# A change to a kernel

A Trainium2 kernel in Tile. Each change is traced through the code before it is run; then its result is given, and at the end why.

## The inputs

From the reference program:

~~~python
D_MODEL = 1024
BATCH = 1
SEQ = 1024
DEPTH = 1
CHUNK = 64
N_ATTN_HEADS = 8
HEAD_DIM = 64
ATTN_WIDTH = N_ATTN_HEADS * HEAD_DIM
CONV_GROUPS = 8
CONV_WIDTH_CH = 512
CONV_K = 3
Q_BLOCK = 128
FFN_HIDDEN = int(math.ceil(8 * D_MODEL / 3 / 256) * 256)
RMS_EPS = 1e-6
_COLS = [ATTN_WIDTH, ATTN_WIDTH, ATTN_WIDTH, N_ATTN_HEADS,
         CONV_WIDTH_CH, CONV_WIDTH_CH, CONV_WIDTH_CH,
         D_MODEL, D_MODEL]
IN_COLS = sum(_COLS)
_SPLITS = list(np.cumsum(_COLS)[:-1])
kernel_name = "hybrid_shortconv_fox_sandwich_block"
_drawn_inputs = setup_inputs
def setup_inputs(seed: int = 0) -> dict:
    key = jax.random.key(seed)
    ks = jax.random.split(key, 12)
    f32 = jnp.float32
    def nrm(k, shape, fan_in):
        return jax.random.normal(k, shape, f32) * (fan_in ** -0.5)
    def gain(k):
        return 1.0 + 0.05 * jax.random.normal(k, (DEPTH, D_MODEL), f32)
    return {
        "x": jax.random.normal(ks[0], (BATCH, SEQ, D_MODEL), f32),
        "norm_mix_pre": gain(ks[1]),
        "norm_mix_post": gain(ks[2]),
        "w_in": nrm(ks[3], (DEPTH, D_MODEL, IN_COLS), D_MODEL),
        "b_f": 2.0 + 0.5 * jax.random.normal(ks[4], (DEPTH, N_ATTN_HEADS), f32),
        "conv_w": nrm(ks[5], (DEPTH, CONV_K, CONV_WIDTH_CH), CONV_K),
        "w_branch": nrm(ks[6], (DEPTH, 2, ATTN_WIDTH, D_MODEL), ATTN_WIDTH),
        "w_out": nrm(ks[7], (DEPTH, D_MODEL, D_MODEL), D_MODEL),
        "norm_ffn_pre": gain(ks[8]),
        "norm_ffn_post": gain(ks[9]),
        "w_gate_up": nrm(ks[10], (DEPTH, D_MODEL, 2 * FFN_HIDDEN), D_MODEL),
        "w_down": nrm(ks[11], (DEPTH, FFN_HIDDEN, D_MODEL), FFN_HIDDEN),
    }
def setup_inputs(seed=0):
    import zlib
    import numpy as np
    out = dict(_drawn_inputs(seed))
    spreads = {}
    factors = {}
    for name, (base, spread) in spreads.items():
        noise = np.random.default_rng([zlib.crc32(name.encode()), seed]).standard_normal(out[name].shape)
        drawn = base * np.exp(spread * noise) if base else spread * noise
        out[name] = __import__('jax').numpy.asarray(drawn.astype(out[name].dtype))
    for name, factor in factors.items():
        out[name] = (out[name] * factor).astype(out[name].dtype)
    return out
~~~

## The kernel

This version passes the check below. Parts that the changes do not touch are left out, as marked.

~~~python
from collections import defaultdict, deque
from contextlib import ExitStack
from types import SimpleNamespace
import concourse.bass as bass
import concourse.tile as tile
from concourse import mybir
from concourse.masks import make_identity, make_upper_triangular
from concourse._compat import with_exitstack
F32 = mybir.dt.float32
F32R = mybir.dt.float32r
AF = mybir.ActivationFunctionType
ALU = mybir.AluOpType
PSUM = bass.MemoryType.PSUM
DRAM = bass.MemoryType.DRAM
P = 128
S = 1024
D = 1024
KT = D // P
ST = S // P
NC = 512
# ... lines 21 to 23 left out
FH = 2816
NF = FH // P
# ... lines 26 to 35 left out
NPRE = 11
B11, B21, B22, T1, T2, T3, T4 = range(7)
A11, A12, A22, S2, S3, S4, S1 = range(7)
# ... lines 39 to 55 left out
):
    n1, n2 = slice(0, NC), slice(NC, S)
    engines = ("tensor", "vector", "scalar", "gpsimd", "sync")
    strict = [()]
    class InOrder:
        def __init__(self, name):
            self.name, self.engine = name, getattr(bass_nc, name)
# ... lines 63 to 79 left out
    def pool(name, bufs=1, side="left", space=None):
        kw = dict(name=name, bufs=bufs)
        if space is not DRAM:
            kw["reuse_waits"] = "tile"
        if space is not None:
            kw["space"] = space
        else:
            kw["side"] = side
        stack = ExitStack()
        ctx.callback(stack.close)
        return stack.enter_context(tc.tile_pool(**kw)), stack.close
    def f32(ap):
        return ap.bitcast(F32)
    def add(o, a, b):
        nc.vector.tensor_tensor(o, a, b, op=ALU.add)
    def sub(o, a, b):
        nc.vector.tensor_tensor(o, a, b, op=ALU.subtract)
    def mul(o, a, b):
        nc.vector.tensor_tensor(o, a, b, op=ALU.mult)
    def pinned(call, *names):
        was, strict[0] = strict[0], names
        call()
        strict[0] = was
    def ahead(call, by=80):
        with tc.high_priority(offset=by):
            call()
    def copy(o, a):
        nc.scalar.activation(o, a, AF.Copy)
    def split(hi, lo, src):
        copy(hi, src)
        sub(lo, src, f32(hi))
    def mm3(ps, a, b, start, stop, **kw):
        ah, al = a
        bh, bl = b
        nc.tensor.matmul(ps, ah, bh, start=start, stop=False, **kw)
        nc.tensor.matmul(ps, ah, bl, start=False, stop=False, **kw)
        nc.tensor.matmul(ps, al, bh, start=False, stop=stop, **kw)
    cpool, _ = pool("const")
    stat, _ = pool("stat", 4, side="right")
    stat.tile([P, 56], F32, name="pad", bufs=1)
    dpool, _ = pool("dram", space=DRAM)
# ... lines 121 to 125 left out
    a_dram = {
# ... lines 127 to 129 left out
    pre_dram = [dpool.tile([2, P, NC], F32, name=f"pre_dram{f}") for f in range(NPRE)]
# ... lines 131 to 144 left out
    def bcast_row(row, p, by=None, **kw):
# ... lines 146 to 150 left out
    def rms_scale(ssq, rest=None, tile_=st_tile, w=1):
        return rms_finish(*rms_root(ssq, rest, tile_, w), tile_, w)
    def rms_root(ssq, rest=None, tile_=st_tile, w=1):
# ... lines 154 to 161 left out
    def rms_finish(va, sq, tile_=st_tile, w=1):
        r0 = tile_("r0", w)
        nc.vector.reciprocal(r0, sq)
        t0, r1 = (tile_(n, w) for n in ("t0", "r1"))
# ... lines 166 to 170 left out
        nc.vector.scalar_tensor_tensor(r1, t0, 1.5, r0, op0=ALU.add, op1=ALU.mult)
        return r1
    zp, z_close = pool("z", side="right")
    def z_tile(name, dt=F32, w=S):
        return zp.tile([P, S], dt, tag="z", name=name, bufs=2)[:, :w]
    h_pool, h_close = pool("h1", side="right")
    def h_pair(name, shape):
        return [h_pool.tile(shape, F32R, name=f"{name}{t}") for t in "hl"]
# ... lines 179 to 187 left out
    ah, ah_close = pool("ah")
# ... lines 189 to 203 left out
    strict[0] = engines
    ap.tile([P, D], F32, tag="hn", name="room", bufs=2)
    xq = deque([load_x(0)])
    for _ in range(4):
# ... lines 208 to 219 left out
    xq.append(load_x(2))
# ... lines 221 to 226 left out
    for _ in range(33):
        nc.tensor.transpose(spin[:, 0, :], ident, ident)
    def split_wv(k, halves="hl"):
        wr = wrs[k].rearrange("p (n c) -> p n c", n=2)
        if "h" in halves:
            copy(wvh[:, k], wr)
        if "l" in halves:
            sub(wvl[:, k], wr, f32(wvh[:, k]))
    def norm_sum(st):
        xt = xq.popleft()
# ... lines 237 to 240 left out
    def norm_rest(st, xt, hn, rs):
        for c in (n1, n2) if st < 2 else (slice(0, D),):
# ... lines 243 to 245 left out
        if st + 3 < ST:
            xq.append(load_x(st + 3))
# ... lines 248 to 251 left out
    hraw = ah.tile([P, KT, NC], F32, name="hraw")
# ... lines 253 to 258 left out
    def upper(st, tps):
        ss = slice(st * P, (st + 1) * P)
        ops = [tuple(t[:, :, ss] for t in b) for b in (hB11, hB21)]
        def rest():
            for q in range(2):
                copy(hraw[:, 4 * q : 4 * q + 4, ss], tps[q])
        return ops, rest
    def turn(st, hn):
        sl = st % 4
        ss = slice(sl * P, (sl + 1) * P)
        tps = [turned(hn, q) for q in range(2)]
        if st < 4:
            ops, rest = upper(st, tps)
            for op, tp in zip(ops, tps):
                split(*op, tp)
            return ops, rest
        b12, b12h, b12l = (
            vf_tile(dt=dt)[:, :NC].rearrange("p (a b) -> p a b", b=P) for dt in (F32, F32R, F32R)
        )
        split(b12h, b12l, tps[0])
        bot = [t[:, :, ss] for t in hB22]
        split(*bot, tps[1])
        copy(b12, tps[0])
        def rest():
            t12, t34 = (
                z_tile(n).rearrange("p (t k s) -> p t k s", t=2, k=4) for n in ("t12", "t34")
            )
            sub(t12[:, 0], b12, hraw[:, 0:4, ss])
            sub(t12[:, 1], tps[1], t12[:, 0])
            sub(t34[:, 0], tps[1], b12)
            sub(t34[:, 1], hraw[:, 4:8, ss], t12[:, 1])
            split(*(t[:, :, :, ss] for t in hT12), t12)
            split(*(t[:, :, :, ss] for t in hT34), t34)
        return [(b12h, b12l), bot], rest
    def w0_tiles():
        return [
            w0.tile([P, KT, P], dt, tag=n, name=n, bufs=1)
            for n, dt in (("r0", F32), ("h0", F32R), ("l0", F32R))
        ]
    PASSES = dict(hh=(0, wvh), lh=(1, wvh), hl=(0, wvl))
    def v_bank():
        return psa.tile([P, 2, NC], F32, tag="pv", name="pv", bufs=2)
    def v_mm(pv, ops, k, which, start=False, stop=False):
        half, w = PASSES[which]
        for n in range(2):
            nc.tensor.matmul(
                pv[:, n, :HV], ops[k // 4][half][:, k % 4, :], w[:, k, n, :],
                start=start, stop=stop,
            )
    def v_out(st, pv):
        vs = av.tile([P, VF + 8], F32, tag="vs", name="vs", bufs=2)[:, :VF]
        copy(vs.rearrange("p (n c) -> p n c", n=2), pv[:, :, :HV])
        nc.gpsimd.dma_start(v_dram[st * P : (st + 1) * P, :], vs[:, :AW])
        return lambda: add(ff[:, st, :], vs[:, AW:VF], bf)
    def v_tile(st, ops, first=None):
        pv = v_bank()
        for k in range(KT):
            src = ops[k // 4]
            for n in range(2):
                mm3(
# ... lines 319 to 324 left out
        if first is not None:
            first()
        v_out(st, pv)()
    def high(op, tp):
        copy(op[0], tp)
    def low(op, tp):
        sub(op[1], tp, f32(op[0]))
    def norm_halves():
        xt = xq.popleft()
        hn = ap.tile([P, D], F32, tag="hn", name="hn", bufs=2)
        sa, sb, rest, neg = (st_tile(n) for n in ("ssq", "nm", "nm", "nm"))
        nc.scalar.activation(hn[:, n1], xt[:, n1], AF.Square, accum_out=sa)
        nc.vector.tensor_tensor_reduce(
            hn[:, n2], xt[:, n2], xt[:, n2], 1.0, 0.0, op0=ALU.mult, op1=ALU.add,
            accum_out=sb,
        )
        nc.vector.tensor_scalar(rest, sb, 1.0 / D, EPS, op0=ALU.mult, op1=ALU.add)
        nc.vector.tensor_scalar(neg, sb, -0.5 / D, -0.5 * EPS, op0=ALU.mult, op1=ALU.add)
        return xt, hn, rms_scale(sa, (rest, neg))
# ... lines 344 to 367 left out
    for k in range(2):
        v0(k, "hh", start=k == 0)
    v0(0, "hl")
    for k in range(2):
        v0(k, "lh")
    v0(1, "hl")
    for k in (2, 3):
        v0(k, "hh")
        v0(k, "lh")
    v0(4, "hh")
    tp1 = [turned(hn1, q) for q in range(2)]
    v0(4, "lh")
    for k in (5, 6, 7):
        for which in ("hh", "lh"):
            v0(k, which)
    v0(2, "hl")
    op1, rest1 = upper(1, tp1)
    for k in (3, 4):
        split_wv(k, "l")
        v0(k, "hl")
# ... lines 388 to 397 left out
    for which in ("hh", "lh", "hl"):
        for k in range(4):
            v1(k, which, start=which == "hh" and k == 0)
    v0(5, "hl")
    for which in ("hh", "lh"):
# ... lines 403 to 405 left out
    hn = norm(2)
    three = norm_sum(3)
    three = norm_rest(3, *three[:2], rms_scale(three[2]))
    cur = turn(2, hn)
    for k in (6, 7):
        v0(k, "hl", stop=k == 7)
    ff0 = v_out(0, pv0)
    rest1()
    for k in range(4, KT):
        v1(k, "hl", stop=k == 7)
    hn = three
    ff1 = v_out(1, pv1)
    ff0()
    ff1()
    sub(mask, tri, ident)
    nc.vector.tensor_scalar(mask, mask, BIG, None, op0=ALU.mult)
    strict[0] = ("vector", "scalar")
    for st in range(2, ST):
        ops, rest = cur
        if st < 4:
            rest()
        if st + 1 < ST:
            cur = turn(st + 1, hn)
        if st + 2 < ST:
            hn = norm(st + 2)
        if st == 3:
            pinned(
                lambda: nc.sync.dma_start(cw, conv_w[0].rearrange("t (c p) -> p t c", p=P)),
                "sync",
            )
        if st + 3 == ST:
            ax_close()
            w0, w0_close = pool("w0", side="right")
            r0, h0, l0 = w0_tiles()
            nc.sync.dma_start(r0, win[:, C_Q : C_Q + P].rearrange("(k p) m -> p k m", p=P))
            split(h0, l0, r0)
        if st + 1 == ST:
            strict[0] = ("vector", "scalar")
        v_tile(st, ops, rest if st + 1 == ST else None)
        if 4 <= st < ST - 1:
            rest()
        if st > 2:
            strict[0] = ()
    ah_close()
    av_close()
    ap_close()
    psa_close()
    wpool, _ = pool("w")
    def flat(t):
        return t.rearrange("p a b -> p (a b)")
    def kblk(t):
        return t.rearrange("p (a b) -> p a b", b=P)
    def wtile(tag, bufs, dt=F32, shape=(P, KT, P)):
        return wpool.tile(list(shape), dt, tag=tag, name=tag, bufs=bufs)
    def raw_t():
        return wtile("raw", 3)
    def hi_t():
        return wtile("hi", 4, F32R)
    def lo_t():
        return wtile("lo", 3, F32R)
    def s4_t():
        return wtile("s4", 1, F32, (P, 4, P))
    def s4h_t():
        return wtile("s4h", 2, F32R, (P, 4, P))
    def s4l_t():
        return wtile("s4l", 2, F32R, (P, 4, P))
    def kmaj(src):
        return src.rearrange("(k p) m -> p k m", p=P)
    LO, UP = slice(0, 4), slice(4, 8)
    def prep_first(src1, there=None):
        if there is None:
            r1 = raw_t()
            nc.sync.dma_start(r1, kmaj(src1))
            h1, l1 = hi_t(), lo_t()
            split(h1, l1, r1)
# ... lines 481 to 487 stand in the diff
        sx = wtile("sx", 1)
        s2, s3 = sx[:, LO], sx[:, UP]
        (pinned if behind else lambda call, _: call())(lambda: sub(s3, a11, a21), "vector")
        s1 = a21
        add(s1, a21, a22)
        sub(s2, s1, a11)
        hx, lx = hi_t(), lo_t()
# ... lines 495 to 509 stand in the diff
    def prep_rest_alone(src1, src2):
        r1 = raw_t()
        nc.sync.dma_start(r1, kmaj(src1))
        return prep_rest(src2, r1, True)
    def bank(psp, name):
        return psp.tile([P, NC], F32, tag="mm", name=name)
    def prod(ps, w, b, first):
        (ah, al), (bh, bl) = w, b
        kw = {} if first else dict(skip_group_check=True)
        for k in range(4):
            mm3(
                ps,
                (ah[:, k, :], al[:, k, :]),
                (bh[:, k, :], bl[:, k, :]),
                first and k == 0,
                k == 3,
                **kw,
            )
    def t_(tmp, name):
        return tmp.tile([P, NC], F32, tag=name, name=name)
    def strassen_firsts(ws, hb, psp, tmp):
        b1s = [bank(psp, "b1") for _ in ws]
        p1s = [t_(tmp, "c21") for _ in ws]
        for w, b1, p1 in zip(ws, b1s, p1s):
            prod(b1, w["A11"], hb[B11], True)
            copy(p1, b1)
        for w, b1 in zip(ws, b1s):
            prod(b1, w["A12"], hb[B21], False)
        return list(zip(b1s, p1s))
    def strassen(w, hb, psp, tmp, p1=None, mid=None):
        b1 = None
        if p1 is None:
            b1 = bank(psp, "b1")
            prod(b1, w["A11"], hb[B11], True)
            p1 = t_(tmp, "c21")
            copy(p1, b1)
        b2, b3 = bank(psp, "b2"), bank(psp, "b3")
        prod(b2, w["S2"], hb[T2], True)
        c12 = t_(tmp, "c12")
        add(c12, p1, b2)
        prod(b3, w["S1"], hb[T1], True)
        c22 = t_(tmp, "c22")
        add(c22, p1, b3)
        if b1 is not None:
            prod(b1, w["A12"], hb[B21], False)
        prod(b2, w["S3"], hb[T3], False)
        add(c22, c22, b2)
        if mid is not None:
            mid()
        prod(b3, w["S4"], hb[B22], False)
        add(c12, c12, b3)
        prod(b2, w["A22"], hb[T4], False)
        c21 = p1
        add(c21, p1, b2)
        return b1, c12, c21, c22
    class Pairs:
        def __init__(self, srcs, prep=None):
            self.srcs = deque(srcs)
            self.q = deque()
            self.prep = prep or prep_pair
        def more(self):
            if self.srcs and len(self.q) < 2:
                self.q.append(self.prep(*self.srcs.popleft()))
        def get(self, more=True):
            while more and len(self.q) < 2 and self.srcs:
                self.more()
            return self.q.popleft()
    t0_, t0_close = pool("att0")
    pp, pp_close = pool("p", 2)
    pst, pst_close = pool("pst", space=PSUM)
    psm, psm_close = pool("psm", 6, space=PSUM)
    def wcols(c0):
        return win[:, c0 : c0 + P]
    jobs = [("qk", j, C_Q + j * P, C_K + j * P) for j in range(4)]
    for m in (0, 2):
        for i in (m, m + 1):
            jobs.append(("z", i, C_GC + i * P, C_HC + i * P))
        jobs.append(("gb", m, C_GB + m * P, C_GB + (m + 1) * P))
    jobs += [("gate", d, C_GATE_C + d * P, C_GATE_A + d * P) for d in range(8)]
    pairs = Pairs([(wcols(a), wcols(b)) for _, _, a, b in jobs[2:]])
    def forget_sums():
        tmp = s4_t().rearrange("p a b -> p (a b)").rearrange("p (n s h) -> n p s h", n=8, s=ST)
# ... lines 592 to 604 left out
        sub(d1, ea, d1)
        ru = ft("ru")
        nc.vector.reciprocal(ru, u1)
        mul(d1, d1, ru)
# ... lines 609 to 616 left out
    def forget_store(logf, pre):
        cps = bank(psm, "cps")[:, : ST * H].rearrange("p (s h) -> p s h", s=ST)
# ... lines 619 to 621 left out
        copy(cs_, cps.rearrange("p s h -> p h s"))
        return cs_
    def forget_turn(cs_):
        ctp = bank(psm, "ctp")[:, :P]
        nc.tensor.transpose(ctp[: H * ST, :], cs_.rearrange("p h s -> p (h s)"), ident)
        cT = t0_.tile([H * ST, P], F32, tag="cT", name="cT")
        copy(cT, ctp[: H * ST, :])
# ... lines 629 to 637 left out
    def k_load(j):
        kl = flat(lo_t()) if j % 2 else z_tile("kl", F32R)
        nc.sync.dma_start(f32(kl), qk_dram[j][1])
        qks[j] = [None, kl]
    def q_load(j):
        qks[j][0] = flat(raw_t()) if j else z_tile("q0")
        nc.sync.dma_start(qks[j][0], qk_dram[j][0])
    def qk_tiles(j):
        stacks[j] = flat(hi_t()), flat(lo_t()), flat(hi_t()), qks[j][1]
    def split_q(j, c):
        qq, (qh, ql, _, _) = qks[j][0], stacks[j]
# ... lines 649 to 652 left out
    def split_k(j, c):
        _, _, kh, kl = stacks[j]
        copy(kh[:, c], f32(kl[:, c]))
        if c.stop == S:
            return lambda: sub(kl, f32(kl), f32(kh))
    def load_v(j):
        if j:
            t = t1.tile([P, ST, P], F32, tag="v", name="v", bufs=2)
        else:
            t = z_tile("v0").rearrange("p (s c) -> p s c", c=P)
# ... lines 663 to 666 left out
    def qk(j, i):
# ... lines 668 to 670 left out
        sps = [pss.tile([P, 2, NC], F32, tag="S", name="sp", bufs=2) for _ in range(1 + wide)]
        parts = [(0, n // 2), (n // 2, n)] if wide else [(0, n)]
        qi = slice(i * P, (i + 1) * P)
        for b, (k0, k1) in enumerate(parts):
            for x, (q_, k_) in enumerate(((qh, kh), (qh, kl), (ql, kh))):
                for e in range(2):
                    r = slice(e * HD, (e + 1) * HD)
# ... lines 678 to 695 left out
    def p_tile(t, e):
        if (t, e) not in ps_:
            if t == 1:
                ps_[t, e] = flat(wtile("sx", 1) if e else raw_t())
# ... lines 700 to 730 left out
    def turn_bank(t, e, half, engine, at_=None):
# ... lines 732 to 735 left out
        if (t, e) not in ptTs:
            ptTs[t, e] = (
                t1.tile([P, ST, P], F32, tag="pT", name="ptT", bufs=6)
                if t
                else raw_t()
            )
        if at_ is None:
# ... lines 743 to 750 left out
        def drain():
            if engine == "ACT":
                copy(o, a)
# ... lines 754 to 766 left out
    def last_pair(w):
        ma, mb = (pst.tile([P, NC], F32, tag=t, name=t) for t in ("ma", "mb"))
        def pr(ps, a, b, first):
            prod(ps, w[a], h1b[b], first)
        c21, c12, c22, c11 = (t_(pp, n) for n in ("c21", "c12", "c22", "so"))
# ... lines 772 to 815 left out
        for slot, (row, half) in enumerate(((k, 1), (k, 0), (4 + k, 0), (4 + k, 1))):
# ... lines 817 to 835 left out
    def wb_load(n):
# ... lines 837 to 849 left out
        first = (A12, A11, S2, S4)[c]
# ... lines 851 to 875 left out
    for hh, hl in (hT12, hT34):
        h1b += [(hh[:, b], hl[:, b]) for b in range(2)]
    for ij, (kind, j, _, _) in enumerate(jobs):
# ... lines 879 to 888 left out
        if ij < 2:
            if ij == 0:
                r1 = raw_t()
                nc.sync.dma_start(r1, kmaj(wcols(jobs[1][2])))
                t0_.tile([P, S], F32, tag="p", name="room", bufs=2)
                h1, l1 = (
                    kblk(t0_.tile([P, S], F32R, tag="cb", name=n, bufs=2)) for n in ("h1", "l1")
# ... lines 896 to 907 left out
            _, c12, c21, c22 = strassen(w, h1b, psm, pp, p1, mid)
        elif ij < len(jobs) - 1:
# ... lines 910 to 916 left out
            c11, c12, c21, c22 = strassen(w, h1b, psm, pp, None, mid)
        else:
# ... lines 919 to 922 left out
            c11, c12, c21, c22 = last_pair(w)
# ... lines 924 to 963 left out
        for _, store in work:
# ... lines 965 to 973 left out
    um = um_pool.tile([P, KT, S], F32, name="um")
# ... lines 975 to 979 left out
            tp_.tile([P, 4, NC], F32R, tag=f"y{t}{n}", name=f"y{t}{n}", bufs=1) for t in "hl"
# ... lines 981 to 983 left out
        return tp_.tile([P, NC], F32, tag="sg", name="sg", bufs=4)
    t1, t1_close = pool("att1")
    strict[0] = engines
# ... lines 987 to 1000 left out
    was, sgs = {}, {}
# ... lines 1002 to 1007 left out
        for n, ns in enumerate((n1, n2)):
# ... lines 1009 to 1014 left out
    def branch_a(d, n, psp, tag):
        ns = (n1, n2)[n]
        ps = psp.tile([P, NC], F32, tag=tag, name="pba")
# ... lines 1018 to 1033 left out
    def inverse_rows(j, psp, tag, bufs=1):
        tr = psp.tile([P, 4, P], F32, tag=tag, name="tr", bufs=bufs)[: 2 * ST, 0, :]
        nc.tensor.transpose(tr, invs[j], ident)
        def drain():
# ... lines 1038 to 1043 left out
            rb = rbs[j] = tp_.tile([P, S], F32, tag="rb", name="rb", bufs=1)
# ... lines 1045 to 1071 left out
    def divide(j, n):
        ns = (n1, n2)[n]
# ... lines 1074 to 1087 left out
            h, l = (wtile("raw", 3, F32R) for _ in range(2))
# ... lines 1089 to 1092 left out
        for hl, t in enumerate((h, l)):
# ... lines 1094 to 1098 left out
        tb[B11] = tuple(khalf(wtile("raw", 3, F32R)) for _ in range(2))
# ... lines 1100 to 1103 left out
        tb[T1] = khalf(wtile("raw", 3, F32R)), khalf(wtile("sx", 1, F32R))
# ... lines 1105 to 1110 left out
    cuts, at = defaultdict(list), defaultdict(list)
# ... lines 1112 to 1217 left out
    psm, psm_close = pool("psm2", 8, space=PSUM)
# ... lines 1219 to 1231 left out
    PAIRS = ST // 2
    firsts, s3 = [None] * PAIRS, [None] * PAIRS
# ... lines 1234 to 1251 left out
    def sums(i, t):
        a11, a12, a21, a22 = blocks(i)
        s3[i] = t
# ... lines 1255 to 1260 left out
    p_s = [
        x for _ in range(2) for x in kept_halves(t0_.tile([P, S], F32, tag="cb", name="p_s", bufs=2))
    ]
    v_s, u_s = ([temps[:, 4 * i + u, :] for u in range(4)] for i in range(2))
    def gate(d, ns, sg=None):
        sg = sg_tile() if sg is None else sg
# ... lines 1267 to 1269 left out
        (wh, wl), (bh, bl) = wb[o], tb[b]
# ... lines 1271 to 1282 left out
    for _ in range(5):
# ... lines 1284 to 1311 left out
    strict[0] = ("tensor", "sync")
# ... lines 1313 to 1318 left out
        for _ in range(2)
# ... lines 1320 to 1329 left out
        x for t in (wtile("raw", 3), wtile("sx", 1)) for x in kept_halves(flat(t))
    ]
    late = {u: [gate(2 * u + 1 - x, n2, late.pop(0)) for x in range(2)] for u in (3, 0)}
    strict[0] = ("tensor", "sync", "vector", "scalar")
# ... lines 1334 to 1349 left out
    for u in range(4):
        load_wo(B21, u)
    for u in range(4):
        prod_b(pbanks[u], A22, u, T4, False)
        copy(v_s[u], pbanks[u])
        prod_b(vbanks[u], A12, u, B21, False)
        copy(u_s[u], vbanks[u])
        for x, t in enumerate((v_s[u], u_s[u])):
            sg = late[u][x]
            merge(2 * u + 1 - x, n2, sg, t, sg)
        if u == 0:
            first_ops(0, [s4h_t(), s4h_t()], [s4l_t(), s4l_t()])
            sums(0, s4_t())
            first_ops(1, hi_t(), lo_t())
    strict[0] = ("sync",)
    for n, o in ((3, T1), (2, T2)):
# ... lines 1366 to 1368 left out
    strict[0] = ()
# ... lines 1370 to 1373 left out
    psm, psm_close = pool("psm3", 4, space=PSUM)
    wy, wy_close = pool("wy", side="right")
    fe, fe_close = pool("fe", 2)
    ep, ep_close = pool("e")
    for n, o in ((4, T3), (5, T4)):
# ... lines 1379 to 1381 left out
    for o in (T3, T4):
# ... lines 1383 to 1385 left out
    def st2(name, bufs=2):
# ... lines 1387 to 1393 left out
    strict[0] = ("vector",)
    for i in range(2, PAIRS):
        first_ops(i, hi_t(), lo_t())
    for i in range(1, PAIRS):
        sums(i, ep.tile([P, 4, P], F32, name="s3") if i == 3 else sx[:, 4 * i - 4 : 4 * i])
    strict[0] = ()
    def load_xt(st):
        xt = ep.tile([P, D], F32, name="xt") if st % 3 == 2 else z_tile("xt")
# ... lines 1402 to 1405 left out
    qas, qbs = ([st2(n, PAIRS) for _ in range(PAIRS)] for n in ("qa", "qb"))
    wob = [t and both(t) for t in wo]
    b1s, b3s, c22s = {}, {}, {}
    def first(i):
        b1s[i] = pk.tile([P, NC], F32, tag="p1", name="p1")
        prod(b1s[i], firsts[i]["A11"], wob[B11], True)
        t = raw_t() if i < 3 else ep.tile([P, KT, P], F32, name="keep")
        keeps.append(flat(t))
        copy(keeps[i][:, n2], b1s[i])
    def second(i):
        q = bank(psm, "q")
        prod(q, firsts[i]["A12"], wob[B21], True)
        add(keeps[i][:, n1], keeps[i][:, n2], q)
        square(keeps[i][:, n1], qas[i][:, 0:1])
    def rest_ops(i):
        a = slice(2 * i * P, (2 * i + 1) * P)
        b = slice((2 * i + 1) * P, (2 * i + 2) * P)
        hx, lx = hi_t(), lo_t()
        split(hx[:, LO], lx[:, LO], um[:, LO, a])
        h1, l1 = hi_t(), lo_t()
        split(h1, l1, um[:, :, b])
        split(hx[:, UP], lx[:, UP], s3[i])
        h4, l4 = s4h_t(), s4l_t()
        split(h4, l4, um[:, UP, a])
        return dict(
            S2=(hx[:, LO], lx[:, LO]), S3=(hx[:, UP], lx[:, UP]),
            S1=(h1[:, LO], l1[:, LO]), A22=(h1[:, UP], l1[:, UP]),
            S4=(h4, l4),
        )
    def p_s2(i):
        prod(b1s[i], rests[i]["S2"], wob[T2], False)
        copy(keeps[i][:, n2], b1s[i])
    def p_s1(i):
        b3s[i] = bank(psm, "b3")
        prod(b3s[i], rests[i]["S1"], wob[T1], True)
    def p_s3(i):
        prod(b1s[i], rests[i]["S3"], wob[T3], False)
        c22s[i] = t_(fe, "c22")
        def keep():
            copy(c22s[i], b1s[i])
            add(c22s[i], c22s[i], b3s[i])
        ahead(keep)
        square(c22s[i], qbs[i][:, 1:2])
    def p_s4(i):
        prod(b3s[i], rests[i]["S4"], wob[B22], False)
        add(keeps[i][:, n2], keeps[i][:, n2], b3s[i])
        square(keeps[i][:, n2], qbs[i][:, 0:1])
    def p_a22(i):
        prod(b1s[i], rests[i]["A22"], wob[T4], False)
        square(b1s[i], qas[i][:, 1:2])
    def e_norm(i):
# ... lines 1457 to 1460 left out
        xp = [xts.popleft() for _ in range(2)]
        ssq = st2("ssq")
        for e, parts in enumerate(
            (((slice(0, D), keeps[i]),), ((n1, b1s[i]), (n2, c22s[i])))
        ):
            for ns, c in parts:
                nc.vector.scalar_tensor_tensor(
                    tt[e][:, ns], c, rs[:, e : e + 1], gpo[:, ns], op0=ALU.mult, op1=ALU.mult
                )
            add(xp[e], xp[e], tt[e])
            rows_ = slice((2 * i + e) * P, (2 * i + e + 1) * P)
# ... lines 1472 to 1474 left out
        for e in range(2):
# ... lines 1476 to 1478 left out
            if 2 * i + 3 + e < ST:
                xts.append(load_xt(2 * i + 3 + e))
        turned.append(tt)
    def e_turn(i):
        for e in range(2):
            st = 2 * i + e
            ss = slice(st * P, (st + 1) * P)
            for q in range(2):
                tp = psm.tile([P, 4, P], F32, tag="mm", name="tp")
# ... lines 1488 to 1494 left out
                ahead(lambda: copy(um[:, 4 * q : 4 * q + 4, ss], tp))
    for step in (first, second):
        step(0)
        step(1)
    for step in (first, second):
        step(2)
        step(3)
    wo[B22] = x_tile(0)
    wob[B22] = both(wo[B22])
    for k in range(4):
        load_wo(B22, k)
    def f_src(f):
        return wgu[:, f * P : (f + 1) * P], wgu[:, FH + f * P : FH + (f + 1) * P]
    FIRSTS = [*range(2, NPRE), 0, 1]
    begun, kept = {}, {}
    def f_begin(n, b1, p1):
        f = FIRSTS[n]
        w, _ = prep_first(f_src(f)[0])
        prod(b1, w["A11"], hb[B11], True)
        pinned(lambda: copy(p1, b1), *(("scalar",) if n >= 8 else ()))
        if f > 1:
            nc.gpsimd.dma_start(pre_dram[f][0], p1)
        begun[n] = w, b1, p1
    def f_end(n, c11):
        f = FIRSTS[n]
        w, b1, p1 = begun.pop(n)
        prod(b1, w["A12"], hb[B21], False)
        copy(c11, b1)
        if f > 1:
            nc.gpsimd.dma_start(pre_dram[f][1], c11)
        else:
            kept[f] = p1, c11
    h2b11 = x_tile(1)
    hb = [both(h2b11)]
    def half_split(b, i):
        ss = slice(2 * i * P, (2 * i + 2) * P)
        split(hb[b][0][:, :, ss], hb[b][1][:, :, ss], um[:, (LO, UP)[b], ss])
    def h2_sums(sl):
        a = slice(sl * P, (sl + 1) * P)
        b = slice(NC + sl * P, NC + (sl + 1) * P)
        b11, b12 = um[:, 0:4, a], um[:, 0:4, b]
        b21, b22 = um[:, 4:8, a], um[:, 4:8, b]
        u, w = wtile("sx", 1), kblk(z_tile("w"))
        sub(u[:, LO], b12, b11)
        sub(u[:, UP], b22, u[:, LO])
        sub(w[:, LO], b22, b12)
        sub(w[:, UP], b21, u[:, UP])
        for o, t in ((T2, u[:, UP]), (T1, u[:, LO]), (T3, w[:, LO]), (T4, w[:, UP])):
            split(hb[o][0][:, :, a], hb[o][1][:, :, a], t)
    rests = [rest_ops(0)]
    p_s2(0)
    p_s1(0)
    for i in range(PAIRS):
        if i + 1 < PAIRS:
            rests.append(rest_ops(i + 1))
        if i:
            p_s1(i)
        p_s3(i)
        if i > 1:
            e_turn(i - 2)
            half_split(B11, i - 2)
        if i + 1 < PAIRS:
            p_s2(i + 1)
        if i == 2:
            hb.append(both(x_tile(2)))
        if i > 1:
            half_split(B21, i - 2)
        p_s4(i)
        p_a22(i)
        e_norm(i)
    hb.append(None)
    hb += [both(x_tile(n, p)) for n, p in ((0, wx), (3, wx), (4, wy), (5, wy))]
    sx = flat(wtile("sx", 1))
    early = [sx[:, n1], sx[:, n2], t_(fe, "c22"), t_(fe, "c22")]
    def begin_early(f):
        if f == 2:
            raw_t()
        f_begin(f, pk.tile([P, NC], F32, tag="p1", name="b1"), early[f])
    def end_early(f):
        f_end(f, flat(s4_t()))
    begin_early(0)
    e_turn(2)
    begin_early(1)
    end_early(0)
    begin_early(2)
    end_early(1)
    begin_early(3)
    e_turn(3)
    end_early(2)
    end_early(3)
    ep_close()
    fe_close()
    psm_close()
    pk_close()
    psm, psm_close = pool("psm4", 8, space=PSUM)
    hc_pool, hc_close = pool("hc")
    fp, fp_close = pool("f", 2)
    hch = hc_pool.tile([P, 4, NC], F32R, name="hch")
    hcl = hc_pool.tile([P, 4, NC], F32R, name="hcl")
    hb[B22] = hch, hcl
    def first_tile(n, name, slot):
        f = FIRSTS[n]
        return um[:, slot, (n1, n2)[f]] if f < 2 else t_(fp, name)
    for n in range(4, NPRE + 1):
        if n < NPRE:
            f_begin(n, bank(psm, "b1"), first_tile(n, "c21", 7))
        if n > 4:
            f_end(n - 1, first_tile(n - 1, "c12", 6))
        if n < 8:
            h2_sums(n - 4)
        if n == 8:
            for sl in range(4):
                a = slice(sl * P, (sl + 1) * P)
                b = slice(NC + sl * P, NC + (sl + 1) * P)
                pinned(lambda: split(hch[:, :, a], hcl[:, :, a], um[:, UP, b]), "scalar")
# ... lines 1610 to 1620 stand in the diff
        sub(ops["S3"], ops["A11"], y1[:, n2])
        sub(ops["S2"], ops["S1"], ops["A11"])
# ... lines 1623 to 1663 stand in the diff
    yb_close()
    gp, gp_close = pool("g")
    gfo = gp.tile([P, D], F32, name="gfo")
    tl = [gp.tile([P, 2, NC], F32, name=f"tl{g}") for g in range(NG)]
    gp.tile([P, D], F32, tag="x2", name="room", bufs=4)
    gp.tile([P, 2, NC], F32, tag="graw", name="room", bufs=4)
    tk = [gp.tile([P, 2, NC], F32, name=f"tk{g}") for g in range(NG)]
    count = {"raw": 0, "ops": 1}
    SETS = TAIL
    def cut(t, g):
        return t[:, : min(2, NK - 2 * g)]
    def g_tile(tag, bufs, dt=F32):
        return gp.tile([P, 2, NC], dt, tag=tag, name=tag, bufs=bufs)
    def d_raw():
        count["raw"] += 1
        n = count["raw"]
        return pairs_of(raw_t()) if n < 3 or n % 2 else g_tile("graw", 4)
    def d_ops():
        n = count["ops"] % SETS
        count["ops"] += 1
        hi = [
            pairs_of(hi_t()) if 2 * n + x < 4 else g_tile("ghi", 2 * SETS - 4, F32R)
            for x in range(2)
        ]
        lo = [
            pairs_of(lo_t()) if 2 * n + x < 3 else g_tile("glo", 2 * SETS - 3, F32R)
            for x in range(2)
        ]
        return (hi[0], lo[0]), (hi[1], lo[1])
    def load_w(h, cols, g, t=None):
        t = cut(d_raw() if t is None else t, g)
        nc.sync.dma_start(t, wd[h][:, 2 * g : min(2 * g + 2, NK), cols])
        return t
    def moving(o, g):
        k, l = cut(tk[g], g), cut(tl[g], g)
        if o == "B11":
            load_w(0, n1, g, k)
            return k, None
        if o == "B21":
            w = load_w(1, n1, g)
            def then():
                if g == 0:
                    load_w(0, n1, g, k)
                sub(k, load_w(0, n2, g), k)
            return w, then
        if o == "T1":
            def then():
                load_w(1, n2, g, l)
                sub(k, l, k)
            return k, then
        if o == "B22":
            def then():
                load_w(0, n1, g, l)
                sub(l, k, l)
            return l, then
        if o == "T2":
            return k, lambda: sub(k, load_w(1, n1, g), k)
        return l if o == "T3" else k, None
    def prep_down(a, b, g):
        ra = cut(d_raw(), g)
        nc.sync.dma_start(
            ra, a_dram[a][g].rearrange("k p c -> p k c")[:, : min(2, NK - 2 * g)]
        )
        rb, then = moving(b, g)
        ha, hb_ = d_ops()
        ha, hb_ = (tuple(cut(t, g) for t in x) for x in (ha, hb_))
        split(*ha, ra)
        split(*hb_, rb)
        if then is not None:
            then()
        return ha, hb_
    prods = [
        ("A11", "B11"), ("A12", "B21"), ("S1", "T1"), ("S4", "B22"),
        ("S2", "T2"), ("S3", "T3"), ("A22", "T4"),
    ]
    jobs_d = deque([(a, b, g) for a, b in prods for g in range(NG)][1:])
    ready = deque([down0])
    def get_down():
        while jobs_d and len(ready) < 3:
            ready.append(prep_down(*jobs_d.popleft()))
        return ready.popleft()
    def banks():
        return [bank(psm, "pd") for _ in range(4)]
    def down(acc, ops, k, sl, start, stop, first):
        (ah, al), (bh, bl) = ops
        ss = slice(sl * P, (sl + 1) * P)
        kw = {} if first else dict(skip_group_check=True)
        mm3(
            acc[sl], (ah[:, k, ss], al[:, k, ss]), (bh[:, k, :], bl[:, k, :]),
            start, stop, **kw,
        )
    def product(acc, first, done, tail=1, between=None):
        for g in range(NG - tail):
            ops = get_down()
            for k in range(min(2, NK - 2 * g)):
                for sl in range(4):
                    at = 2 * g + k
                    down(acc, ops, k, sl, first and at == 0, at == NK - 1, first)
# ... lines 1762 to 1767 left out
        for sl in range(4):
            for g, ops in late:
                for k in range(min(2, NK - 2 * g)):
                    down(acc, ops, k, sl, False, 2 * g + k == NK - 1, first)
            done(sl)
    def quarter(slot):
        return [um[:, slot + sl // 2, (sl % 2) * NC : (sl % 2 + 1) * NC] for sl in range(4)]
    p1, c22, c11, c12 = (quarter(s_) for s_ in (4, 6, 0, 2))
    def wide(name, w=4):
        return gp.tile([P, w], F32, name=name)
    sums = {n: wide(f"sum_{n}") for n in ("c11", "c12", "c22", "c21", "both", "rest", "neg")}
    wide("pad", 72)
    def sq_scale(o, c, key, sl):
        junk = gp.tile([P, NC], F32, tag="junk", name="junk", bufs=2)
        nc.scalar.activation(junk, c, AF.Square, accum_out=sums[key][:, sl : sl + 1])
        mul(o, c, gfo[:, n1 if key in ("c11", "c21") else n2])
# ... lines 1784 to 1787 left out
    def finish(tile_, xt, rs, parts):
        for ns, c in parts:
            nc.vector.scalar_tensor_tensor(c, c, rs, xt[:, ns], op0=ALU.mult, op1=ALU.add)
            nc.sync.dma_start(o2d[tile_ * P : (tile_ + 1) * P, ns], c)
    rs0, xts0 = [], []
    def rows_0(sl):
        if sl == 0:
            for t in range(4):
                xts0.append(load_x2(t))
                sq_scale(c12[t], c12[t], "c12", t)
            add(sums["both"], sums["c11"], sums["c12"])
            rs0.append(rms_scale(sums["both"], None, wide, 4))
        finish(sl, xts0[sl], rs0[0][:, sl : sl + 1], ((n1, c11[sl]), (n2, c12[sl])))
    xts1 = []
    def rows_1(sl):
        xts1.append(load_x2(4 + sl))
        sq_scale(c22[sl], c22[sl], "c22", sl)
        if sl == 3:
            for n, f in (("rest", 1.0), ("neg", -0.5)):
                nc.vector.tensor_scalar(
                    sums[n], sums["c22"], f / D, f * EPS, op0=ALU.mult, op1=ALU.add
                )
    def last(sl):
        sq_scale(p1[sl], xb[sl], "c21", sl)
        one = slice(sl, sl + 1)
        rs = rms_scale(sums["c21"][:, one], [sums[n][:, one] for n in ("rest", "neg")])
        finish(4 + sl, xts1[sl], rs, ((n2, c22[sl]), (n1, p1[sl])))
    def to(dst, how, *src):
        return lambda sl: how(dst[sl], *(t[sl] for t in src))
    pinned(lambda: ready.extend(prep_down(*jobs_d.popleft()) for _ in range(2)), "sync")
    xb = banks()
    product(xb, True, to(p1, copy, xb))
    nc.sync.dma_start(gfo, norm_ffn_post[0].partition_broadcast(P))
    yb_ = banks()
    product(yb_, True, to(c11, add, p1, yb_))
    zb = banks()
    product(zb, True, to(c22, copy, zb))
    product(
        zb, False, to(c12, copy, zb),
        between=lambda sl: sq_scale(c11[sl], c11[sl], "c11", sl),
    )
    product(xb, False, to(c12, add, c12, xb))
    product(xb, False, to(c22, add, c22, xb), between=rows_0)
# ... lines 1831 to 1840 left out
def kernel(**inputs):
# ... lines 1842 to 1850 left out
    for name in _INS:
        a = _np.ascontiguousarray(inputs[name])
        arrays[f"in_{name}_dram"] = a
        args.append(
            nc.dram_tensor(
                f"in_{name}_dram", a.shape, _mybir.dt.from_np(a.dtype), kind="ExternalInput"
            ).ap()
        )
    for i, (shape, dtype) in enumerate(_OUTS):
        dt = _mybir.dt.from_np(_np.dtype(dtype))
        args.append(nc.dram_tensor(f"out_{i}_dram", shape, dt, kind="ExternalOutput").ap())
# ... lines 1862 to 1865 left out
~~~

## The check

Each version is built for the chip and then run in the instruction-level simulator with its race detector on. The run must end, and the outputs must be finite and agree with the reference within bounds. A version can fail by a data race, a semaphore race, a deadlock, NaN or inf, wrong values, a read of memory that it has not written, or a refusal by the build. The simulator fills memory that was never written with NaN and refuses most reads of bytes that still belong to an earlier tile. Tile gives a tile its slot at its first write; tiles of one tag take their slots in the order in which the code first writes them, while other ready work may be reordered; a deadlock over slots is found when the kernel is built.

## Change 1, to the kernel above

~~~diff
--- before.py
+++ after.py
@@ -481,7 +481,7 @@
         else:
             r1, h1, l1 = there
         return dict(A11=(h1[:, LO], l1[:, LO]), A12=(h1[:, UP], l1[:, UP])), r1
-    def prep_rest(src2, r1, behind=False):
+    def prep_rest(src2, r1, behind=False, keep=None):
         r2 = raw_t()
         nc.sync.dma_start(r2, kmaj(src2))
         a11, a12, a21, a22 = r1[:, LO], r1[:, UP], r2[:, LO], r2[:, UP]
@@ -495,15 +495,17 @@
         split(hx, lx, sx)
         h2, l2 = hi_t(), lo_t()
         split(h2, l2, r2)
-        s4 = s4_t()
+        ops = dict(
+            S2=(hx[:, LO], lx[:, LO]), S3=(hx[:, UP], lx[:, UP]),
+            S1=(h2[:, LO], l2[:, LO]), A22=(h2[:, UP], l2[:, UP]),
+        )
+        s4 = a12 if keep == "there" else s4_t()
         sub(s4, a12, s2)
+        if keep:
+            return {**ops, "S4": s4, "raw": r1}
         h4, l4 = s4h_t(), s4l_t()
         split(h4, l4, s4)
-        return dict(
-            S2=(hx[:, LO], lx[:, LO]), S3=(hx[:, UP], lx[:, UP]),
-            S1=(h2[:, LO], l2[:, LO]), A22=(h2[:, UP], l2[:, UP]),
-            S4=(h4, l4),
-        )
+        return {**ops, "S4": (h4, l4)}
     def prep_pair(src1, src2):
         w, r1 = prep_first(src1)
         return {**w, **prep_rest(src2, r1)}
@@ -1610,11 +1612,15 @@
     wd = wdn.rearrange("(k h p) d -> h p k d", h=2, p=P)
     def pairs_of(t):
         return flat(t).rearrange("p (a b) -> p a b", a=2)
+    def y_base(k):
+        return 4 * (k % 2) if k < 4 else 0
     def y_slot(f):
-        return um[:, 4 * (f // 2 % 2) + f % 2, :]
+        return um[:, y_base(f // 2) + f % 2, :]
     def y_sums(k):
         y1, y2 = y_slot(2 * k), y_slot(2 * k + 1)
-        u = um[:, 4 * (k % 2) + 2 : 4 * (k % 2) + 4, :].rearrange("p a (b c) -> p (a b) c", b=2)
+        u = um[:, y_base(k) + 2 : y_base(k) + 4, :].rearrange(
+            "p a (b c) -> p (a b) c", b=2
+        )
         ops = dict(A11=y1[:, n1], A12=y2[:, n1], A22=y2[:, n2])
         ops |= {f"S{n + 1}": u[:, n] for n in range(4)}
         add(ops["S1"], y1[:, n2], ops["A22"])
@@ -1623,41 +1629,192 @@
         sub(ops["S4"], ops["A12"], ops["S2"])
         for o, t in ops.items():
             nc.gpsimd.dma_start(a_dram[o][k // 2][k % 2], t)
+    def gated(f, ns, g, u):
+        y = y_slot(f)[:, ns]
+        nc.scalar.activation(y, g, AF.Sigmoid)
+        mul(y, y, g)
+        mul(y, y, u)
+    class Later:
+        slots = dict(c21=4, c12=5, c22=6)
+        def __init__(self):
+            self.count = dict.fromkeys(self.slots, 0)
+        def tile(self, shape, dt, tag, name):
+            self.count[tag] += 1
+            return um[:, self.slots[tag], (n1, n2)[self.count[tag] % 2]]
+    first2, last2 = slice(0, 2), slice(2, 4)
+    left, right = slice(0, NC // 2), slice(NC // 2, NC)
+    def quarters(t):
+        return {B11: t[:, first2, left], B21: t[:, last2, left], B22: t[:, last2, right]}
+    def b_level(za):
+        hh, ll = quarters(hch), quarters(hcl)
+        b12 = hch[:, first2, right], hcl[:, first2, right]
+        room = [um[:, 7, n].rearrange("p (a b) -> p a b", a=2) for n in (n1, n2)]
+        za = za.rearrange("p (n a b) -> n p a b", n=2, a=2)
+        r1, r2, r3, r4 = room[0], room[1], za[0], za[1]
+        h = {o: f32(t) for o, t in hh.items()}
+        l = {o: f32(t) for o, t in ll.items()}
+        h12, l12 = (f32(t) for t in b12)
+        t2h, t2l, t3h, t3l, t4h, t4l = (
+            t2.tile([P, 2, NC // 2], F32R, name=f"t2{n}{x}") for n in range(3) for x in "hl"
+        )
+        sub(r1, h12, h[B11])
+        sub(r3, l12, l[B11])
+        add(r1, r1, r3)
+        sub(r2, h[B22], r1)
+        add(r2, r2, l[B22])
+        split(t2h, t2l, r2)
+        sub(r3, h[B22], h12)
+        sub(r4, l[B22], l12)
+        add(r3, r3, r4)
+        split(t3h, t3l, r3)
+        sub(r4, h[B21], r2)
+        add(r4, r4, l[B21])
+        split(t4h, t4l, r4)
+        split(*b12, r1)
+        ops = {o: (hh[o], ll[o]) for o in (B11, B21, B22)}
+        return {**ops, T1: b12, T2: (t2h, t2l), T3: (t3h, t3l), T4: (t4h, t4l)}
+    def a_level(s4, raw):
+        a11, a12, a21, a22 = s4[:, first2], s4[:, last2], raw[:, 4:6], raw[:, 6:8]
+        s3_ = raw[:, first2]
+        h0, l0 = s4h_t(), s4l_t()
+        split(h0, l0, s4)
+        sub(s3_, a11, a21)
+        add(a21, a21, a22)
+        sub(a11, a21, a11)
+        sub(a12, a12, a11)
+        h1, l1 = s4h_t(), s4l_t()
+        split(h1, l1, raw[:, UP])
+        za, zb = (kblk(z_tile(n, F32R)) for n in ("l2a", "l2b"))
+        split(za[:, LO], za[:, UP], s4)
+        split(zb[:, first2], zb[:, last2], s3_)
+        return dict(
+            A11=(h0[:, first2], l0[:, first2]), A12=(h0[:, last2], l0[:, last2]),
+            S1=(h1[:, first2], l1[:, first2]), A22=(h1[:, last2], l1[:, last2]),
+            S2=(za[:, 0:2], za[:, 4:6]), S4=(za[:, 2:4], za[:, 6:8]),
+            S3=(zb[:, first2], zb[:, last2]),
+        )
+    def prod2(ps, o, b, first=False):
+        (ah, al), (bh, bl) = o, b
+        for k in range(2):
+            mm3(
+                ps, (ah[:, k, :], al[:, k, :]), (bh[:, k, :], bl[:, k, :]),
+                first and k == 0, k == 1, skip_group_check=True,
+            )
+    def prep_even(f):
+        a, b = f_src(f)
+        w, r1 = prep_first(a)
+        return {**w, **prep_rest(b, r1, keep="own")}
+    def prep_odd(f, even):
+        a, b = f_src(f)
+        w, r1 = prep_first(a)
+        w |= prep_rest(b, r1, keep="there")
+        return w, a_level(even["S4"], r1)
+    class Block:
+        def __init__(self, f, w):
+            self.f, self.w = f, w
+        def a11(self):
+            self.b1, self.p1 = bank(psm, "b1"), t_(later, "c21")
+            prod(self.b1, self.w["A11"], hb[B11], True)
+            copy(self.p1, self.b1)
+        def s2(self):
+            self.b2, self.c12 = bank(psm, "b2"), t_(later, "c12")
+            prod(self.b2, self.w["S2"], hb[T2], True)
+            add(self.c12, self.p1, self.b2)
+        def s1(self):
+            self.b3, self.c22 = bank(psm, "b3"), t_(later, "c22")
+            prod(self.b3, self.w["S1"], hb[T1], True)
+            add(self.c22, self.p1, self.b3)
+        def a12(self):
+            prod(self.b1, self.w["A12"], hb[B21], False)
+        def s3(self):
+            prod(self.b2, self.w["S3"], hb[T3], False)
+            add(self.c22, self.c22, self.b2)
+        def a22(self):
+            prod(self.b2, self.w["A22"], hb[T4], False)
+            add(self.p1, self.p1, self.b2)
+            gated(self.f, n1, self.b1, self.p1)
+        def end(self):
+            gated(self.f, n2, self.c12, self.c22)
+    def two_blocks(x, y, w2, more):
+        zb_ = bank(psm, "zb")
+        tq = um[:, 7, n1]
+        for step in (x.a11, x.s2, x.s1, x.a12, x.s3):
+            step()
+        more()
+        for step in (y.a11, x.a22, y.s2, y.s1, y.a12, y.s3):
+            step()
+        prod2(zb_[:, right], w2["S1"], hb2[T1], True)
+        prod2(zb_[:, left], w2["A11"], hb2[B11])
+        copy(tq[:, left], zb_[:, left])
+        prod2(x.b3[:, left], w2["A12"], hb2[B21])
+        prod2(x.b3[:, right], w2["S4"], hb2[B22])
+        add(x.c12, x.c12, x.b3)
+        prod2(y.b3[:, left], w2["A22"], hb2[T4])
+        add(y.c12, y.c12, y.b3)
+        prod2(zb_[:, left], w2["S2"], hb2[T2])
+        copy(tq[:, right], zb_[:, left])
+        add(x.c12, x.c12, tq)
+        add(x.c12[:, right], x.c12[:, right], zb_[:, right])
+        x.end()
+        y.a22()
+        prod2(zb_[:, left], w2["S3"], hb2[T3])
+        for n in (left, right):
+            add(y.c12[:, n], y.c12[:, n], zb_[:, left])
+        add(y.c12[:, right], y.c12[:, right], zb_[:, right])
+        y.end()
+    def down_first():
+        ra, rb = pairs_of(raw_t()), pairs_of(raw_t())
+        nc.sync.dma_start(ra, a_dram["A11"][0].rearrange("k p c -> p k c"))
+        nc.sync.dma_start(rb, wd[0][:, 0:2, n1])
+        ops = [(pairs_of(hi_t()), pairs_of(lo_t())) for _ in range(2)]
+        split(*ops[0], ra)
+        split(*ops[1], rb)
+        return ops
     rest = Pairs([f_src(f) for f in range(NPRE)], prep_rest_alone)
     for _ in range(2):
         rest.more()
-    whole = Pairs([f_src(f) for f in range(NPRE, NF)])
-    for f in range(NF):
-        if f < NPRE:
-            if f in kept:
-                p1, g1 = kept[f]
-            else:
-                p1 = t_(fp, "c21")
-                nc.gpsimd.dma_start(p1, pre_dram[f][0])
-                g1 = z_tile("c11", w=NC)
-                nc.gpsimd.dma_start(g1, pre_dram[f][1])
-            _, g2, u1_, u2 = strassen(rest.get(False), hb, psm, fp, p1, rest.more)
+    for f in range(NPRE):
+        if f in kept:
+            p1, g1 = kept[f]
         else:
-            g1, g2, u1_, u2 = strassen(whole.get(), hb, psm, fp)
+            p1 = t_(fp, "c21")
+            nc.gpsimd.dma_start(p1, pre_dram[f][0])
+            g1 = z_tile("c11", w=NC)
+            nc.gpsimd.dma_start(g1, pre_dram[f][1])
+        _, g2, u1_, u2 = strassen(rest.get(False), hb, psm, fp, p1, rest.more)
         if f == NPRE - 1:
-            whole.q.append(whole.prep(*whole.srcs.popleft()))
-        yf = y_slot(f)
-        sgs = z_tile("sgf")
-        for g, u, ns in ((g1, u1_, n1), (g2, u2, n2)):
-            sg = sgs[:, ns]
-            nc.scalar.activation(sg, g, AF.Sigmoid)
-            mul(sg, sg, g)
-            mul(yf[:, ns], sg, u)
+            lone = prep_pair(*f_src(NPRE))
+        gated(f, n1, g1, u1_)
+        gated(f, n2, g2, u2)
         if f % 2:
             y_sums(f // 2)
-        if f == NF - 2:
-            ra, rb = pairs_of(raw_t()), pairs_of(raw_t())
-            nc.sync.dma_start(ra, a_dram["A11"][0].rearrange("k p c -> p k c"))
-            nc.sync.dma_start(rb, wd[0][:, 0:2, n1])
-            down0 = [(pairs_of(hi_t()), pairs_of(lo_t())) for _ in range(2)]
-            split(*down0[0], ra)
-            split(*down0[1], rb)
     fp_close()
+    t2, t2_close = pool("t2")
+    later = Later()
+    even = prep_even(NPRE + 1)
+    g1, g2, u1_, u2 = strassen(lone, hb, psm, later)
+    gated(NPRE, n1, g1, u1_)
+    gated(NPRE, n2, g2, u2)
+    y_sums(NPRE // 2)
+    ahead_of = {}
+    for f in range(NPRE + 1, NF, 2):
+        room = z_tile("tsum") if f == NPRE + 1 else None
+        odd, w2 = prep_odd(f + 1, even)
+        if room is not None:
+            hb2 = b_level(room)
+        x, y = Block(f, even), Block(f + 1, odd)
+        def more():
+            if f + 2 < NF:
+                ahead_of["even"] = prep_even(f + 2)
+            else:
+                ahead_of["down"] = down_first()
+        strict[0] = ("tensor",)
+        two_blocks(x, y, w2, more)
+        strict[0] = ()
+        even = ahead_of.get("even")
+        y_sums(f // 2)
+    down0 = ahead_of["down"]
+    t2_close()
     hc_close()
     wy_close()
     wx_close()
~~~

### Trace

1. The diff, hunk by hunk.
- Hunks 1 and 2: `prep_rest` gains `keep`. With `keep` it returns S4 as an unsplit F32 tile: tag `s4` (bufs 1) for "own", or in place in `r1[:, UP]` for "there".
- Hunk 3: `y_base(k)` moves the y slots of `um` to 0..3 for k ≥ 4. `gated` computes in place in `y_slot` and drops `sgf`. `Later` serves c21, c12, c22 from `um` slots 4, 5, 6. `b_level`, `a_level`, `prod2`, `Block`, `two_blocks` add a second Strassen level for the S4·B22 product of two blocks. Touched: pool `t2`, `um[:, 7]`, tags raw (3), hi (4), lo (3), sx (1), s4 (1), s4h/s4l (2), z (2), mm (8 banks), `hch`/`hcl`.

2. `um` map. f = 0..7 use bases 0, 4, 0, 4 as before; f ≥ 8 uses slots 0..3. `y_sums(3)` is the last user of 4..7, so `Later` and `um[:, 7]` are free from f = 11; these are slices of one tile, tracked by access. `kept[0]` is `um[:, 7, n1]`, `um[:, 6, n1]`, read at f = 0 and first overwritten by `y_sums(1)` at f = 3. `Later` count 1 gives n2 to `lone`; count 2 gives n1 to x, count 3 gives n2 to y. The two blocks never share a half. `gated` writes y before reading it, and g, u lie elsewhere.

3. Second-level algebra. `a_level`: s3_ = a11−a21, a21 becomes S1, a11 becomes S2, a12 becomes S4. `split(h0, l0, s4)` precedes the in-place edits; `raw[:, UP]` then holds S1 and A22; `za` holds S2, S4 with hi in 0:4 and lo in 4:8, as the dict slices it. `s3_ = raw[:, first2]` overwrites the odd block's first-level a11 after `sub(s2, s1, a11)` has read it. `b_level`: r1 = T1, r2 = T2, r3 = T3, r4 = T4; `split(*b12, r1)` overwrites B12 after its last read, `sub(r4, l[B22], l12)`.
With P1 = A11·B11 and so on: x left receives P2 (in `x.b3`) + P1 (`tq` left) = C11. x right receives P3 + (P1+P6) + P5 = C12. y left receives A22·T4 + (P1+P6+P7) = C21, with the sign as in the first level's `prod(b2, w["A22"], hb[T4])`. y right receives (P1+P6+P7) + P5 = C22. All four match.

4. `zb_` written-bits. Can `prod2(zb_[:, left], ..., hb2[B11])`, without `first`, add onto stale data? The Trainium skill, PSUM page, states that a first matmul clears the bits of the whole bank on the written quadrants, and that a later one overwrites where the bit is clear. `prod2(zb_[:, right], ..., True)` clears the bank over 128 partitions, so the left half overwrites. The page's idiom asks for disjoint columns, which left and right are, and for the first-flag matmul to come first; the same page says matmuls complete in program order, and `strict[0] = ("tensor",)` pins that order. `x.b3`, `y.b3` have bits set by `s1`, and `add(self.c22, self.p1, self.b3)` reads them before `prod2` accumulates.

5. Does `strassen(lone, hb, ...)` see a damaged B22? It reads `hb[B22]` = `hch, hcl` whole and is written before `b_level`, so `split(*b12, r1)` waits on those matmuls. Afterwards `Block` has no step using `hb[B22]`.

6. PSUM slots. One trip takes `zb_`, three banks for x, three for y: 7 of 8. By first write: x.b1, x.b2, x.b3, y.b1, y.b2, y.b3, zb_. The next trip's x.b1 is the eighth; its x.b2 takes a slot freed once a previous-trip bank is read. Every reader (`gated`, the adds) belongs to the earlier trip, so no cycle closes.

7. hi and lo tags. Each prep makes three hi and three lo tiles. Order for trip f = 12: even (h1e, hxe, h2e), odd (h1o, hxo, h2o), next even. lo, 3 slots: l1o needs l1e (read last by `x.a12`), lxo needs lxe (`x.s3`), l2o needs l2e (`x.a22`). PE order is x.a11, s2, s1, a12, s3, y.a11, x.a22, y.s2, y.s1. `y.a11` needs l1o, after `x.a12`; `y.s2` needs lxo, after `x.s3`; `y.s1` needs l2o, after `x.a22`, which is why `x.a22` stands before it. Next even needs l1o (`y.a12`), lxo (`y.s3`), l2o (`y.a22`), all before the next trip. hi has one slot more and follows the same chain.
Do the waiting splits block what x needs? `strict[0]` is `()` during the preps, so ACT and DVE work is free to reorder. `x.a22` reads only even operands and waits on `add(self.c22, self.c22, self.b2)`, which has no dependence on odd prep.

8. raw, s4, s4h, sx. raw order: r1e, r2e, r1o, r2o, r1e', r2e'. r1e is freed after `sub(s4, a12, s2)`, r2e after its split. r1e' needs r2e or r1o; r2e' needs r1o or r2o. r2o is freed after `split(h2, l2, r2)` (after `x.a22`). r1o is freed after `a_level`'s splits.
`split(h1, l1, r1)` reads r1o whole and waits for `x.a12`; the in-place `sub(s4, a12, s2)` waits on it, then `a_level`'s h1, za, zb. These are needed only at `prod2`, after `y.s3`. s4h: h0, h1 fill both slots; the next trip's pair waits on this trip's `prod2`, and nothing in this trip waits on them. s4: next even's tile waits for `split(za..., s4)`, which does not depend on it. sx: sxo is freed by `split(hx, lx, sx)` and `sub(s4, a12, s2)`, then sxe' follows.

9. z tag, 2 slots, first trip. Three tiles exist: `tsum`, `l2a`, `l2b`. `tsum` is created first but first written in `b_level` (`sub(r3, l12, l[B11])`), after `a_level` writes `l2a` and `l2b`. Slots go at the first write, in written order: `l2a`, `l2b`, then `tsum`. So `tsum` needs one of the other two released.
`l2a` holds S2 and S4: last read by `prod2(zb_[:, left], w2["S2"], hb2[T2])`. `l2b` holds S3: read only by `prod2(zb_[:, left], w2["S3"], hb2[T3])`.
`hb2[T3]` is `split(t3h, t3l, r3)`, and r3 = `za[0]` lies in `tsum`. So `l2b` is not released until `tsum` is written.
`hb2[T2]` is `split(t2h, t2l, r2)`; r2 = `h[B22] − r1`, after `add(r1, r1, r3)`, which reads r3 in `tsum`. So `l2a` is not released until `tsum` is written either.
Both slots are held by tiles whose readers wait on `tsum`, and `tsum` waits for a slot. The early `room = z_tile("tsum")` call reserves nothing. `z_tile` fixes `bufs=2`.

10. Remaining places. `t2` holds six tiles of 2·256·4 = 2048 bytes, 12 KiB per partition, opened after `fp_close()` frees three tags of 2 × 2 KiB, also 12 KiB. New DVE operations take at most one PSUM input: `gated` reads `b1` with y in SBUF, the adds read one bank each. `down_first` takes raw, hi and lo slots released within the last trip. The body of `InOrder` is left out.

11. Weighing. Algebra, written-bits, banks and the hi, lo, raw, s4 tags close. The z tag forms a cycle on the first paired trip: `tsum` waits for the release of `l2a` or `l2b`, and both releases depend on products built from `tsum`. It holds on every schedule, and a deadlock over slots is found at build time, ahead of anything in the run. The forecast is a deadlock.

Verdict before the run: it deadlocks (chance of passing: 12 in 100).

### Result

The version deadlocked.

~~~text
DeadlockException: Deadlock detected!
Tile tsum_8647 (needed by I-8694, InstTensorTensor from kernel.py::65) is waiting for a slot of tag 'z' of pool 'z' (bufs=2); all of that tag's slots are held by l2a_8681, l2b_8682.
Tile s4h_8989 (needed by I-8991, InstActivation from kernel.py::65) is waiting for a slot of tag 's4h' (without tag= or offset=, a tile's tag is its name) of pool 'w' (bufs=2); all of that tag's slots are held by s4h_8669, s4h_8677.
Tile raw_9075 (needed by I-9076, InstDMACopy from kernel.py::65) is waiting for a slot of tag 'raw' (without tag= or offset=, a tile's tag is its name) of pool 'w' (bufs=3); all of that tag's slots are held by raw_8785, raw_8968, raw_8974.
Tile hi_8970 (needed by I-8972, InstActivation from kernel.py::65) is waiting for a slot of tag 'hi' (without tag= or offset=, a tile's tag is its name) of pool 'w' (bufs=4); all of that tag's slots are held by hi_8664, hi_8781, hi_8791, hi_8795.
Tile lo_8796 (needed by I-8798, InstTensorTensor from kernel.py::65) is waiting for a slot of tag 'lo' (without tag= or offset=, a tile's tag is its name) of pool 'w' (bufs=3); all of that tag's slots are held by lo_8665, lo_8782, lo_8792.
If the tiles on a line above must be live at the same time, raise bufs= for their tag or give some of them another tag.
  line 2019, in kernel: with _tile.TileContext(nc) as tc:
~~~

## Trying a fix

Step 9 found this: on tag `z`, `tsum_8647` waits while `l2a_8681` and `l2b_8682` hold both slots (bufs=2). The waits for `s4h_8989`, `raw_9075`, `hi_8970` and `lo_8796` fit the stalled second-level products. `tsum` has to be written and released before `l2b` needs its slot.

~~~diff
--- before.py
+++ after.py
@@ -1799,8 +1799,7 @@
     ahead_of = {}
     for f in range(NPRE + 1, NF, 2):
-        room = z_tile("tsum") if f == NPRE + 1 else None
+        if f == NPRE + 1:
+            hb2 = b_level(z_tile("tsum"))
         odd, w2 = prep_odd(f + 1, even)
-        if room is not None:
-            hb2 = b_level(room)
         x, y = Block(f, even), Block(f + 1, odd)
         def more():
~~~

`b_level` now writes `tsum` first. Its readers need only `hch`, `hcl`, `um[:, 7]` and the `t2` tiles, so `tsum` is released without any product of `two_blocks`; `l2b` then takes its slot. The overwrite of B12 still follows the matmuls of `lone`. The hi, lo, raw and s4h chains close when recounted with `z` free. The remaining risk is a second fault that the build error hid, in space, left-out ordering code or rounding of the second level. Chance of passing: 82 in 100.

The patched version passed the check.

The run confirms that writing `tsum` first clears the deadlock and that no second fault stood behind it in the check; the patched version was not run on a chip. The patch cures the fault and keeps the whole change. What it adds is one wait: in the first paired trip, the first write of `l2b` waits for the last read of `tsum`. Later trips write only `l2a` and `l2b`, so no other place needs mending.

## Why change 1 failed

The deciding rule comes from the check's description: a tile gets its slot at its first write, and tiles of one tag are first written in code order. Before the change, this stretch used tag `z` for `c11` and `sgf`: the last readers of `c11` needed `sgf`, but the two slots held both, and the readers of `sgf` needed no `z` tile written later. A deadlock over slots is found when the kernel is built; with the failing order of first writes, three tiles are needed at once in two slots and no schedule exists.

On a chip. The build stops while the instructions are being ordered, so no program exists and nothing reaches a chip.

The trace in hindsight. Step 9 decided it, with the cycle and the tile names that the message reports. Two details elsewhere are off. In step 7, `strict[0]` is `()` for `prep_odd` and the first `prep_even` only, since `more()` runs each later `prep_even` under `("tensor",)`, which does not name the vector or scalar engine. In step 2, `um[:, 7, n1]` is first overwritten at f = 0, in place by `add(c21, p1, b2)`, not by `y_sums(1)`.

The waits on `s4h`, `raw`, `hi` and `lo` in the message do not refute steps 7 and 8: the patched version leaves those tags' uses unchanged and passes, so they followed from the stall. Step 7's freedom to reorder rested on the left-out `InOrder` body. The passing run settles steps 3 and 4 for the simulator only. The trace named no second fault, and the run showed none.

To carry over. When a change adds scratch tiles to a tag with few slots, order them by first write rather than by the `tile()` call. Then check that, for at least one of the tiles holding the slots, no reader depends on the tile still waiting.
